# A change to a kernel

A Trainium2 kernel in raw Bass. Each change is traced through the code before it is run; then its result is given, and at the end why.

## The inputs

From the reference program:

~~~python
D_MODEL = 1024
BATCH = 1
SEQ = 2048
DEPTH = 1
HEAD_DIM = 64
GLA_HEADS = 4
GLA_DK = 32
GLA_DV = 64
GLA_RANK = 16
GLA_TAU = 16.0
GLA_CHUNK = 64
DSA_HEADS = 4
IDX_HEADS = 8
IDX_DIM = 64
DSA_TOPK_MAX = 256
Q_BLOCK = 128
SWA_HEADS = 8
SWA_KV_HEADS = 2
SWA_GROUP = SWA_HEADS // SWA_KV_HEADS
WINDOW = 128
D_MIX = GLA_HEADS * GLA_DV + DSA_HEADS * HEAD_DIM + SWA_HEADS * HEAD_DIM
REL_BUCKETS = 32
REL_MAX_DIST = 128
BIAS_HEADS = DSA_HEADS + SWA_HEADS
N_GROUPS = 4
EXPERTS_PER_GROUP = 8
N_EXPERTS = N_GROUPS * EXPERTS_PER_GROUP
TOP_K_IN_GROUP = 2
D_EXPERT = 512
EXPERT_BLOCK = 128
PLE_DIM = 256
EPS = 1e-6
IN_SPLITS = (
    GLA_HEADS * GLA_DK, GLA_HEADS * GLA_DK, GLA_HEADS * GLA_DV, GLA_HEADS * GLA_DV, GLA_RANK,
    DSA_HEADS * HEAD_DIM, HEAD_DIM, HEAD_DIM, IDX_HEADS * IDX_DIM, IDX_DIM, IDX_HEADS,
    SWA_HEADS * HEAD_DIM, SWA_KV_HEADS * HEAD_DIM, SWA_KV_HEADS * HEAD_DIM,
)
D_IN = sum(IN_SPLITS)
_drawn_inputs = setup_inputs
def setup_inputs(seed: int = 0) -> dict:
    key = jax.random.key(seed)
    ks = jax.random.split(key, 24)
    f32 = jnp.float32
    def nrm(k, shape, scale):
        return jax.random.normal(k, shape, f32) * scale
    return {
        'x': nrm(ks[0], (BATCH, SEQ, D_MODEL), 1.0),
        'p': nrm(ks[1], (DEPTH, BATCH, SEQ, PLE_DIM), 1.0),
        'rel_bias': nrm(ks[2], (REL_BUCKETS, BIAS_HEADS), 0.5),
        'g_mix': 1.0 + nrm(ks[3], (DEPTH, D_MODEL), 0.05),
        'w_in': nrm(ks[4], (DEPTH, D_MODEL, D_IN), D_MODEL ** -0.5),
        'gla_w_alpha': nrm(ks[5], (DEPTH, GLA_RANK, GLA_HEADS * GLA_DK), GLA_RANK ** -0.5),
        'gla_b_alpha': nrm(ks[6], (DEPTH, GLA_HEADS * GLA_DK), 0.1),
        'gla_g_norm': 1.0 + nrm(ks[7], (DEPTH, GLA_DV), 0.05),
        'swa_sinks': nrm(ks[8], (DEPTH, SWA_HEADS), 0.5),
        'w_out': nrm(ks[9], (DEPTH, D_MIX, D_MODEL), D_MIX ** -0.5),
        'g_ffn': 1.0 + nrm(ks[10], (DEPTH, D_MODEL), 0.05),
        'w_router_group': nrm(ks[11], (DEPTH, D_MODEL, N_GROUPS), D_MODEL ** -0.5),
        'b_router_group': nrm(ks[12], (DEPTH, N_GROUPS), 0.01),
        'w_router_expert': nrm(ks[13], (DEPTH, D_MODEL, N_EXPERTS), D_MODEL ** -0.5),
        'b_router_expert': nrm(ks[14], (DEPTH, N_EXPERTS), 0.01),
        'w_expert_gate': nrm(ks[15], (DEPTH, N_EXPERTS, D_MODEL, D_EXPERT), D_MODEL ** -0.5),
        'w_expert_up': nrm(ks[16], (DEPTH, N_EXPERTS, D_MODEL, D_EXPERT), D_MODEL ** -0.5),
        'w_expert_down': nrm(ks[17], (DEPTH, N_EXPERTS, D_EXPERT, D_MODEL), D_EXPERT ** -0.5),
        'w_ple': nrm(ks[18], (DEPTH, PLE_DIM, D_MODEL), PLE_DIM ** -0.5),
        'g_ple': 1.0 + nrm(ks[19], (DEPTH, D_MODEL), 0.05),
        'w_ple_gate': nrm(ks[20], (DEPTH, D_MODEL, D_MODEL), D_MODEL ** -0.5),
        'g_final': 1.0 + nrm(ks[21], (D_MODEL,), 0.05),
    }
def setup_inputs(seed=0):
    import zlib
    import numpy as np
    out = dict(_drawn_inputs(seed))
    spreads = {}
    factors = {'swa_sinks': 25.567, 'b_router_group': 4.235, 'b_router_expert': 4.846}
    for name, (base, spread) in spreads.items():
        noise = np.random.default_rng([zlib.crc32(name.encode()), seed]).standard_normal(out[name].shape)
        drawn = base * np.exp(spread * noise) if base else spread * noise
        out[name] = __import__('jax').numpy.asarray(drawn.astype(out[name].dtype))
    for name, factor in factors.items():
        out[name] = (out[name] * factor).astype(out[name].dtype)
    return out
~~~

## The kernel

This version passes the check below. Parts that the changes do not touch are left out, as marked.

~~~python
from contextlib import ExitStack
import numpy as np
import concourse.bass as bass
from concourse import mybir
F32 = mybir.dt.float32
BF16 = mybir.dt.bfloat16
F32R = mybir.dt.float32r
I32 = mybir.dt.int32
F16 = mybir.dt.float16
U8 = mybir.dt.uint8
ALU = mybir.AluOpType
ACT = mybir.ActivationFunctionType
AX = mybir.AxisListType.X
ts = bass.ts
P = 128
L = 2048
# ... lines 17 to 19 left out
CH = 512
# ... lines 21 to 29 left out
TOPK = 256
# ... lines 31 to 33 left out
NG, EPG, NE, FE = 4, 8, 32, 512
# ... lines 35 to 65 left out
SCORED = list(range(2, NT))
GROUPS = [(2, 3), (4, 5, 6, 7), (8, 9, 10, 11), (12, 13, 14, 15)]
GROUP_OF = {j: g for g, js in enumerate(GROUPS) for j in js}
LOW = 12
NRELU = 3
# ... lines 71 to 77 stand in the diff
    return P * (j + 1)
def chunks(j):
    return [(c, min(c + CH, width(j))) for c in range(0, width(j), CH)]
def scores_of(S_low, S_high, j):
    tile, first = (S_low, SCORED[0]) if j < LOW else (S_high, LOW)
    at = sum(width(i) for i in range(first, j))
    return tile[:, at:at + width(j)]
def project_and_select(nc, outer, keep, home, x, g_mix, w_in, rel_bias, proj_f, proj_t, mask_dram, bias_rows, ident, ident_ready, layer_in, w_ple, e_dram, e_squares, prefetch):
    early, body = ExitStack(), ExitStack()
    with body as ctx:
        def sb(name, shape, dt=F32, stack=ctx):
            return stack.enter_context(nc.sbuf_tensor("p1_" + name, shape, dt))
        used = []
        def sem(name):
            used.append(nc.alloc_semaphore("p1_" + name))
            return used[-1]
# ... lines 94 to 96 left out
        S_low = sb("S_low", [P, sum(width(j) for j in SCORED if j < LOW)])
# ... lines 98 to 101 left out
        S_high = sb("S_high", [P, sum(width(j) for j in range(LOW, NT))])
# ... lines 103 to 108 left out
        relu = sb("relu", [P, NRELU, 2, CH])
        above, equal = sb("above", [P, L], U8), sb("equal", [P, L], U8)
        rank = sb("rank", [P, L], F16)
        sign_of = rank[:, :].bitcast(U8).rearrange("p (c n) -> p c n", c=2)
        tri, tri_big = sb("tri", [P, P]), sb("tri_big", [P, P])
        hidden_first = sb("hidden_first", [P, 2 * P], U8)
        gain = sb("gain", [P, KD])
        ss, rs = sb("ss", [P, NT]), sb("rs", [P, NT])
# ... lines 117 to 123 stand in the diff
        rows_a, rows_s = sb("rows_a", [AH, 384]), sb("rows_s", [SH, 384])
        psX = ctx.enter_context(nc.psum_tensor("p1_psX", [P, 2, CH], F32))
        psP = ctx.enter_context(nc.psum_tensor("p1_psP", [P, 2, CH], F32))
        psI = ctx.enter_context(nc.psum_tensor("p1_psI", [P, NI, 2, CH], F32))
        lower = psX[:, 0, 0:4].bitcast(I32)
# ... lines 129 to 134 left out
        pool_set = sem("pool_set")
# ... lines 136 to 138 left out
        stored = [sem(f"stored{b}") for b in range(NSTAGE)]
        sv_stored = [sem(f"sv_stored{b}") for b in range(2)]
        w_ready = sem("w_ready")
        qI_loaded = [sem(f"qI_loaded{b}") for b in range(2)]
        rel_done, relu_done, weighed = sem("rel_done"), sem("relu_done"), sem("weighed")
# ... lines 144 to 153 stand in the diff
        e_done, e_squared, e_copied = sem("e_done"), sem("e_squared"), sem("e_copied")
        e_stored = [sem(f"e_stored{b}") for b in range(NSLOT)]
        products = []
        for c in range(NCH):
            products += [("f", m, c) for m in range(5)] + [("t", 512, 200, c * TPC + t) for t in range(TPC)]
# ... lines 159 to 162 left out
        place = {p[:3] if p[0] == "f" else (p[1], p[3]): i for i, p in enumerate(products)}
        through, n = {}, 0
        for i, p in enumerate(products):
# ... lines 166 to 174 left out
        for j in SCORED:
# ... lines 176 to 178 left out
        NREL = n
        pieces = [(j, i, ci) for j in SCORED for i in range(IP) for ci in range(len(chunks(j)))]
# ... lines 181 to 189 left out
        order = [("Q", 0), ("Q", 1), ("X", 0), ("X", 1), first(0, 0), first(1, 0), ("Q", 2), first(2, 0), first(3, 0), first(4, 0), ("X", 2)]
        order += [narrow(t) for t in range(4)] + [("Q", 3), first(0, 1), first(1, 1), ("X", 3)] + [first(m, 1) for m in (2, 3, 4)]
        done = 0
        for t in range(4, 8):
            order += [narrow(t)] + [("R", done + i) for i in range(2)]
            done += 2
        for i in range(place["f", 0, 2], len(products)):
            there = [j for j in SCORED if place[512, j // TPC * TPC + TPC - 1] + 1 <= i]
            upto = min(first_rel[there[-1], IP - 1] + len(chunks(there[-1])), done + 5)
# ... lines 199 to 206 stand in the diff
            masked, flips, counted, out = {}, {}, {}, []
            steps = [(g, b) for g in range(len(GROUPS)) for b in range(NBITS, -2, -1)]
            next_step = 0
            def on_pe(k):
                nonlocal pe_at, next_pe
                while next_pe <= k:
                    kind, i = order[next_pe]
# ... lines 214 to 218 left out
                    elif kind == "R":
                        j, _, ci = pieces[i]
                        c0, c1 = chunks(j)[ci]
                        pe_at = max(pe_at, act_done.get(("R", i - NI), 0.0)) + 0.2 + 0.9 * (c1 - c0) / CH
                    pe_done[order[next_pe]] = pe_at
                    next_pe += 1
            def on_dve():
                nonlocal dve_at, next_step
                while next_step < len(steps):
                    g, b = steps[next_step]
                    js = GROUPS[g]
# ... lines 230 to 244 stand in the diff
            ahead, k = list(helped), 0
            while k < len(order) or ahead:
                on_dve()
                ready = flips.get(ahead[0], 1e9) if ahead else 1e9
                if k < len(order) and order[k][0] in "XQ":
                    if order[k][0] == "Q":
                        act_at += 5.0
                        out.append(order[k])
                    k += 1
                    continue
                if k < len(order):
                    on_pe(k)
                    kind, i = order[k]
                    item = pe_done[order[k]]
                    if kind == "R" and i >= NRELU:
                        item = max(item, masked["piece", i - NRELU])
                else:
# ... lines 262 to 268 stand in the diff
                assert item < 1e9
                act_at = max(act_at, item)
                if kind == "M":
                    act_at += 0.65 if products[i][0] == "f" else 0.45
                    act_done["M", i] = act_at
                else:
                    j, h, ci = pieces[i]
                    c0, c1 = chunks(j)[ci]
                    act_at += 0.15 + 0.85 * (c1 - c0) / CH
                    act_done["R", i] = act_at
                    act_at += 0.1 + 1.2 * (c1 - c0) / CH
                    pool_at = max(pool_at, act_at + 0.2) + 2 * (0.25 + 1.05 * (c1 - c0) / CH)
                    masked["piece", i] = pool_at
                    if h == IP - 1 and ci == len(chunks(j)) - 1:
                        pool_at += 0.6
                        masked[j] = pool_at
                out.append(order[k])
                k += 1
            on_dve()
            assert next_step == len(steps)
            return out, pe_at, act_at, dve_at
        act_order, *ends = deal()
        assert [o for o in act_order if o[0] != "C"] == [o for o in order if o[0] != "X"]
        block = ctx.enter_context(nc.Block())
        @block.sync
        def _(sp):
# ... lines 295 to 323 left out
            for i, p in enumerate(products):
# ... lines 325 to 352 left out
                if i == len(products) - 8:
                    sp.wait_ge(rel_done, NREL)
                    sp.wait_ge(summed, NREL)
# ... lines 356 to 364 left out
        def _(pool):
            pool.memset(ident[:, :], 0.0).then_inc(ident_ready, 1)
            pool.wait_ge(ident_ready, 1)
            pool.affine_select(out=ident[:, :], in_=ident[:, :], compare_op=ALU.not_equal, fill=1.0, base=0,
                               pattern=[[-1, P]], channel_multiplier=1).then_inc(ident_ready, 1)
# ... lines 370 to 378 stand in the diff
                pool.wait_ge(rs_done, 2 * t + 1)
                pool.tensor_tensor(rs[:, t:t + 1], ss[:, t:t + 1], half[:, :], ALU.pow).then_inc(rs_done, 1)
# ... lines 381 to 394 stand in the diff
                inverse_root(t)
            def weigh_ready(c):
                pool.wait_ge(small_done, TPC * (c + 1))
                w = small[:, TPC * c:TPC * (c + 1), HD:HD + IH]
                pool.tensor_scalar(w, w, IH ** -0.5 * HD ** -0.5, None, ALU.mult).then_inc(w_ready, 1)
            def load_qI(j):
                n = j - SCORED[0]
# ... lines 402 to 408 left out
            def add(j, i, ci):
                n = first_rel[j, i] + ci
                c0, c1 = chunks(j)[ci]
                dst = scores_of(S_low, S_high, j)[:, c0:c1]
                pool.wait_ge(weighed, 2 * n + 1)
                if i == 0:
                    pool.engine_nop().then_inc(half_summed, 1)
                else:
                    pool.wait_ge(summed, n + 1 - len(chunks(j)))
                    pool.tensor_tensor(dst, dst, relu[:, n % NRELU, 0, 0:c1 - c0], ALU.add).then_inc(half_summed, 1)
                pool.wait_ge(weighed, 2 * n + 2)
                pool.wait_ge(half_summed, n + 1)
                pool.tensor_tensor(dst, dst, relu[:, n % NRELU, 1, 0:c1 - c0], ALU.add).then_inc(summed, 1)
# ... lines 422 to 434 left out
            for j in SCORED:
# ... lines 436 to 442 left out
                pool.wait_ge(summed, first_rel[j, IP - 1] + len(chunks(j)))
                diag = scores_of(S_low, S_high, j)[:, width(j) - P:width(j)]
                pool.tensor_tensor(diag, tri_big[:, :], diag, ALU.add).then_inc(S_masked, 1)
            for b in range(2):
                pool.wait_ge(qI_loaded[b], 16 * len(SCORED) // 2)
            for j in SCORED:
                pool.wait_ge(chosen, j - SCORED[0] + 1)
                pool.dma_start(mask_dram[j, :, 0:width(j)], scores_of(S_low, S_high, j).bitcast(U8)[:, 0:width(j)]).then_inc(mask_stored, 16)
            pool.wait_ge(mask_stored, 16 * NT)
        @block.scalar
        def _(act):
            def square(t):
                act.wait_ge(x_loaded[t % NX], 16 * (t // NX + 1))
                act.wait_ge(squared, t)
                act.activation(relu[:, 0, :, :].rearrange("p a d -> p (a d)"), xt[:, t % NX, :], ACT.Square, scale=D ** -0.5,
                               accum_out=ss[:, t:t + 1]).then_inc(squared, 1)
# ... lines 459 to 476 left out
            def relu_of(n):
# ... lines 478 to 480 left out
                if n >= NRELU:
                    act.wait_ge(summed, n + 1 - NRELU)
                else:
                    act.wait_ge(squared, NT)
                act.activation(relu[:, n % NRELU, :, 0:c1 - c0], psI[:, n % NI, :, 0:c1 - c0], ACT.Relu).then_inc(relu_done, 1)
            def weigh(n):
# ... lines 487 to 490 left out
                if n == first_rel[LOW, 0]:
                    act.wait_ge(mm_done, FIRST_N)
                act.wait_ge(relu_done, n + 1)
                for half in range(2):
                    src = relu[:, n % NRELU, half, 0:c1 - c0]
                    dst = scores_of(S_low, S_high, j)[:, c0:c1] if (i, half) == (0, 0) else src
                    h = HD + 2 * i + half
# ... lines 498 to 517 stand in the diff
                        square(t)
                elif kind == "M":
                    copy(i)
                elif kind == "R":
                    if act_order[at - 1][0] != "R":
                        relu_of(i)
                    if act_order[at + 1][0] == "R":
# ... lines 525 to 531 left out
            def result(i):
# ... lines 533 to 537 left out
                act.activation(dst, ps, ACT.Square, scale=D ** -0.5, accum_out=e_squares[:, t:t + 1]).then_inc(e_squared, 1)
# ... lines 539 to 550 left out
        def _(pe):
# ... lines 552 to 560 left out
            def product(i):
# ... lines 562 to 564 left out
                if p[0] == "f":
                    m, c = p[1], p[2]
                    n = sum(w for _, w in tiles[m][1])
# ... lines 568 to 592 left out
            def rel(n):
# ... lines 594 to 596 left out
                if (i, ci) == (0, 0):
                    pe.wait_ge(qI_loaded[b % 2], 16 * (b // 2 + 1))
                    pe.wait_ge(copied, place["f", 0, (width(j) - 1) // CH] + 1)
# ... lines 600 to 629 left out
            pe.wait_ge(relu_done, NREL)
# ... lines 631 to 636 left out
        def _(dve):
            steps = 0
            def chain(ins):
                nonlocal steps
                ins.then_inc(step, 1)
                steps += 1
                return steps
            def scale(t):
# ... lines 645 to 653 left out
            scale(0)
            for t in range(NT):
                if t + 1 < NT:
                    scale(t + 1)
                copy_x(t)
            def count(jj, j, value):
                W = width(j)
                return dve.tensor_scalar((above, equal)[jj % 2][:, 0:W], scores_of(S_low, S_high, j), value, None,
                                         ALU.is_ge, ALU.add, accum_out=cnt[:, jj:jj + 1])
            def search(g):
                n = len(GROUPS[g])
                for j in GROUPS[g]:
                    dve.wait_ge(S_masked, j - SCORED[0] + 1)
                for jj, j in enumerate(GROUPS[g]):
                    if jj >= 2:
                        dve.wait_ge(step, steps - 1)
                    at = chain(count(jj, j, 0.0))
                dve.wait_ge(step, at)
                at = chain(dve.tensor_scalar(lower[:, 0:n], cnt[:, 0:n], float(TOPK), -1.0, ALU.is_lt, ALU.mult))
                dve.wait_ge(step, at)
                turned_bits = g * (NBITS + 1) + 1
                dve.tensor_scalar(flip[:, 0:n], lower[:, 0:n], 1 << (NBITS - 1), None, ALU.bitwise_xor).then_inc(flipped, 1)
                dve.wait_ge(flipped, turned_bits)
                for b in range(NBITS - 1, -1, -1):
                    own = 2 if (g, b) in turns else n
                    for jj, j in enumerate(GROUPS[g][0:own]):
                        if jj >= 2:
# ... lines 681 to 689 stand in the diff
                                             op0=ALU.bitwise_xor, op1=ALU.bitwise_xor).then_inc(flipped, 1)
                    dve.wait_ge(flipped, turned_bits)
            def settle(g):
                v = flip[:, 2:4]
                side, up, low, high, carried, change = (ints[:, i, :] for i in range(6))
                for jj in (2, 3):
                    W = width(GROUPS[g][jj])
                    at = chain(dve.tensor_scalar((above, equal)[jj % 2][:, 0:W], scores_of(S_low, S_high, GROUPS[g][jj]), flip[:, jj:jj + 1].bitcast(F32), None,
                                                 ALU.is_gt, ALU.add, accum_out=cnt[:, jj:jj + 1]))
                at = chain(dve.tensor_scalar(side, v, 31, None, ALU.arith_shift_right))
                dve.wait_ge(step, at)
                at = chain(dve.tensor_tensor(up, v, side, ALU.bitwise_xor))
                dve.wait_ge(step, at)
                chain(dve.tensor_scalar(low, up, 0xFFFF, None, ALU.bitwise_and))
                at = chain(dve.tensor_scalar(high, up, 16, None, ALU.logical_shift_right))
                dve.wait_ge(step, at)
                at = chain(dve.tensor_scalar(low, low, 1.0, None, ALU.add))
                dve.wait_ge(step, at)
                at = chain(dve.scalar_tensor_tensor(out=carried, in0=low, scalar=65536.0, in1=high, op0=ALU.is_ge, op1=ALU.add))
                dve.wait_ge(step, at)
                at = chain(dve.tensor_scalar(low, low, 0xFFFF, None, ALU.bitwise_and))
                dve.wait_ge(step, at)
                at = chain(dve.tensor_scalar(high, carried, 16, None, ALU.logical_shift_left))
                dve.wait_ge(step, at)
                at = chain(dve.tensor_tensor(high, high, low, ALU.bitwise_or))
                dve.wait_ge(step, at)
                chain(dve.tensor_tensor(change, high, up, ALU.bitwise_xor))
                at = chain(dve.tensor_scalar(side, cnt[:, 2:4], float(TOPK), -1.0, ALU.is_ge, ALU.mult))
                dve.wait_ge(step, at)
                at = chain(dve.tensor_tensor(change, change, side, ALU.bitwise_and))
# ... lines 720 to 725 stand in the diff
                    s = scores_of(S_low, S_high, j)
                    v = flip[:, jj:jj + 1].bitcast(F32)
                    chain(dve.tensor_scalar(equal[:, 0:W], s, v, None, ALU.is_equal))
                    at = chain(dve.tensor_scalar(above[:, 0:W], s, v, None, ALU.is_gt, ALU.add, accum_out=need[:, 0:1]))
                    dve.wait_ge(step, at)
                    chain(dve.tensor_scalar(need[:, 1:2], need[:, 0:1], -1.0, float(TOPK), ALU.mult, ALU.add))
                    at = chain(dve.tensor_tensor_scan(rank[:, 0:W], equal[:, 0:W], equal[:, 0:W], 0.0, ALU.add, ALU.bypass))
                    dve.wait_ge(step, at)
                    at = chain(dve.scalar_tensor_tensor(out=equal[:, 0:W], in0=rank[:, 0:W], scalar=need[:, 1:2], in1=equal[:, 0:W], op0=ALU.is_le, op1=ALU.mult))
# ... lines 735 to 745 stand in the diff
def row_broadcast(ap, n):
    return bass.AP(ap.tensor, ap.offset, [[0, P], [1, n]])
def mixer_home(nc, outer, home):
    at = 0
    def view(n, *shape):
# ... lines 751 to 758 left out
    def sem(name):
        return outer.enter_context(nc.semaphore("p2_" + name))
# ... lines 761 to 765 left out
    assert at <= KD * L
# ... lines 767 to 803 left out
def mixers(nc, outer, used, kA, small, loads, mask_dram, o_dram, y_dram, ident):
    with ExitStack() as ctx:
        def sb(name, shape, dt=F32):
            return ctx.enter_context(nc.sbuf_tensor("p2_" + name, shape, dt))
        held = []
        def sem(name):
            held.append(nc.alloc_semaphore("p2_" + name))
            return held[-1]
# ... lines 812 to 855 left out
        psX = ctx.enter_context(nc.psum_tensor("p2_psX", [P, NX, CH], F32))
# ... lines 857 to 917 left out
        for p in range(NT):
# ... lines 919 to 925 left out
            order = []
# ... lines 927 to 970 left out
        def _(sp):
            def load_mask(i):
                j = ORDER[i]
                sp.dma_start(mask[:, i % 2, 0:width(j)], mask_dram[j, :, 0:width(j)]).then_inc(mask_loaded[i % 2], 16)
# ... lines 975 to 1095 left out
        def _(act):
            def scale_qA(i):
                act.wait_ge(qA_loaded[i % 2], 16 * (i // 2 + 1))
                act.activation(qA[:, i % 2, :, :], qA[:, i % 2, :, :], ACT.Copy, scale=HD ** -0.5).then_inc(qA_scaled, 1)
            def scale_qS(n):
                act.wait_ge(qS_loaded[n % 2], 32 * (n // 2 + 1))
                act.activation(qS[:, n % 2, :, :], qS[:, n % 2, :, :], ACT.Copy, scale=HD ** -0.5).then_inc(qS_scaled, 1)
            scale_qA(0)
            scale_qS(0)
            for item in items:
                kind = item[0]
                if kind == "E":
                    u, h = item[1], item[2]
                    at, i = divmod(u, AP2)
                    W = width(block_of(u))
# ... lines 1111 to 1113 left out
                    act.activation(logits[:, u % 2, h, 0:W], logits[:, u % 2, h, 0:W], ACT.Exp, bias=top[:, u % 4, 1, h:h + 1],
                                   accum_out=den[:, at % 2, 2 * i + h:2 * i + h + 1]).then_inc(exp_done, 1)
# ... lines 1116 to 1131 left out
                elif kind == "e":
                    n, k = item[1], item[2]
                    act.wait_ge(w_neg, n + 1)
                    for h in (2 * k, 2 * k + 1):
                        act.activation(lg[:, n % 2, h, :], lg[:, n % 2, h, :], ACT.Exp, bias=stats[:, n % 2, 2, h:h + 1],
                                       accum_out=stats[:, n % 2, 4, h:h + 1]).then_inc(w_exp, 1)
# ... lines 1138 to 1153 left out
                elif kind == "g":
# ... lines 1155 to 1157 left out
                    if i == 0:
                        act.wait_ge(g_loaded[b], 48 * (r // 2 + 1))
                        act.activation(gq[:, b, :], gq[:, b, :], ACT.Copy, scale=GK ** -0.5).then_inc(g_acted, 1)
                    elif i == 1:
                        act.wait_ge(g_step, 7 * r + 1)
                        act.activation(qd[:, b, :], qd[:, b, :], ACT.Exp, scale=-1.0).then_inc(g_acted, 1)
                        act.wait_ge(g_acted, done + 2)
                        act.activation(qd[:, b, :], qd[:, b, :], ACT.Ln, bias=1.0).then_inc(g_acted, 1)
# ... lines 1166 to 1328 left out
        def _(dve):
# ... lines 1330 to 1336 left out
            for item in items:
                kind = item[0]
                if kind == "Q":
                    u, ci = item[1], item[2]
                    at, i = divmod(u, AP2)
                    W = width(block_of(u))
# ... lines 1343 to 1350 left out
                    if c1 == W:
# ... lines 1352 to 1359 left out
                        dve.tensor_reduce(top[:, u % 4, 0, :], dst[:, :, 0:W], AX, ALU.max).then_inc(top_done, 1)
# ... lines 1361 to 1376 left out
                elif kind == "q":
# ... lines 1378 to 1386 left out
                    if n == 0:
                        for a in (2 * part, 2 * part + 1):
                            heads = lambda t: t.rearrange("p (g a) k -> p g a k", g=SKV)[:, :, a, first:KEYS]
                            ins = dve.tensor_tensor(heads(lg[:, 0, :, :]), psL[:, :, (a % 2) * KEYS + first:(a % 2 + 1) * KEYS], heads(nearW[:, :, :]), ALU.add)
# ... lines 1391 to 1488 left out
def mix_weights(nc, outer, ctx):
# ... lines 1490 to 1493 left out
    return w, wr, br, gain, [outer.enter_context(nc.semaphore(f"p5_w_loaded{k}")) for k in range(KD)], outer.enter_context(nc.semaphore("p5_gain_loaded")), outer.enter_context(nc.semaphore("p5_r_loaded"))
# ... lines 1495 to 1497 left out
    _, wr, br, gain, _, gain_loaded, r_loaded = weights
# ... lines 1499 to 1503 left out
def mix(nc, outer, used, o_dram, x, weights, h_dram, f_dram, ident, router, load_slice, load_rest):
    with ExitStack() as ctx:
        def sb(name, shape, dt=F32):
            return ctx.enter_context(nc.sbuf_tensor("p5_" + name, shape, dt))
        def sem(name):
            return outer.enter_context(nc.semaphore("p5_" + name))
# ... lines 1510 to 1630 left out
        def _(act):
# ... lines 1632 to 1637 left out
            def square(t):
                act.wait_ge(h_done, 2 * t + 2)
                act.wait_ge(squared, t)
                act.activation(junk[:, :], h[:, t % NB, :], ACT.Square, scale=D ** -0.5, accum_out=ss[:, t:t + 1]).then_inc(squared, 1)
# ... lines 1642 to 1699 left out
def route(nc, outer, router, slots, gates, rows, blocks, ident, prefetch, p, w_ple, room, e_dram, e_squares, f_dram, xb, x_loaded):
    with ExitStack() as ctx:
        def sb(name, shape, dt=F32):
            return ctx.enter_context(nc.sbuf_tensor("p6_" + name, shape, dt))
        def sem(name):
            return outer.enter_context(nc.semaphore("p6_" + name))
        BIG = 64.0
        LAST = NT - EARLY
        NBX = NBLK + 2
# ... lines 1709 to 1711 left out
        before = sb("before", [P, P])
# ... lines 1713 to 1729 left out
        full, order = sb("full", [P, NE]), sb("order", [P, NE])
# ... lines 1731 to 1748 left out
        step = sem("step")
# ... lines 1750 to 1765 left out
        def _(pool):
# ... lines 1767 to 1773 left out
            pool.affine_select(out=before[:, :], in_=before[:, :], compare_op=ALU.is_gt, fill=0.0, base=0, pattern=[[1, P]], channel_multiplier=-1).then_inc(made, 1)
            for par in range(2):
                pool.wait_ge(step, SLOTS_AT)
# ... lines 1777 to 1779 left out
        def _(act):
# ... lines 1781 to 1785 left out
            def result(t):
# ... lines 1787 to 1790 left out
                act.activation(emb[:, u % 4, :], psE[:, t % 2, :, :].rearrange("p a n -> p (a n)"), ACT.Square, scale=D ** -0.5,
                               accum_out=e_squares[:, t:t + 1]).then_inc(e_squared, 1)
# ... lines 1793 to 1796 left out
            act.wait_ge(step, 2)
            act.activation(vg[:, :, :], vg[:, :, :], ACT.Exp).then_inc(acted, 1)
            for t in range(OWN, LAST):
# ... lines 1800 to 1802 left out
                if t == OWN + RANKED_AT:
                    act.wait_ge(step, R_AT)
# ... lines 1805 to 1810 left out
        def _(pe):
# ... lines 1812 to 1830 left out
            for t in range(OWN, LAST):
# ... lines 1832 to 1834 left out
                if t == OWN + RANKED_AT:
                    pe.wait_ge(made, 7)
                    pe.wait_ge(step, BOTH_AT)
# ... lines 1838 to 1840 left out
                if t - OWN in PLACED_BESIDE:
                    c = PLACED_BESIDE.index(t - OWN)
                    pe.wait_ge(step, PLACED_AT[c])
# ... lines 1844 to 1847 left out
        def _(dve):
            n = 0
            def after(ins):
                nonlocal n
                ins.then_inc(step, 1)
                n += 1
                dve.wait_ge(step, n)
# ... lines 1855 to 1951 left out
def expert_weights(nc, outer, low, wd):
    gu_loaded = [[outer.enter_context(nc.semaphore(f"p7_{name}_loaded{par}")) for par in range(2)] for name in ("gate", "up")]
    return low, wd, gu_loaded, outer.enter_context(nc.semaphore("p7_d_loaded"))
def load_gate_up(sp, weights, m, e, par, w):
    low, _, gu_loaded, _ = weights
    sp.dma_start(low[:, par, m, :, :].bitcast(F32), w[0, bass.ds(e, 1), :, :].rearrange("a (k p) f -> p (a k) f", p=P)).then_inc(gu_loaded[m][par], 16)
def load_down(sp, weights, e, par, w):
    _, wd, _, d_loaded = weights
    sp.dma_start(wd[:, par, :, :], w[0, bass.ds(e, 1), :, :].rearrange("a (k p) f -> p (a k) f", p=P)).then_inc(d_loaded, 16)
def first_gathers(nc, outer, ctx, router):
    slots = router[:, :, :].rearrange("p j e -> p (j e)")[:, 0:NBLK + 2].bitcast(I32)
    xb = ctx.enter_context(nc.sbuf_tensor("p7_xb", [P, 2, D], F32))
    return slots, xb, [outer.enter_context(nc.semaphore(f"p7_x_loaded{b}")) for b in range(2)]
def experts(nc, outer, f_dram, weights, w_gate, w_up, w_down, gathers, y_dram, blocks, ident, load_next, load_tail, wg, wg_high, wg_loaded):
    with ExitStack() as ctx:
        def sb(name, shape, dt=F32):
            return ctx.enter_context(nc.sbuf_tensor("p7_" + name, shape, dt))
        def sem(name):
            return outer.enter_context(nc.semaphore("p7_" + name))
        KF = FE // P
        HK = KD // 2
        NBX = NBLK + 2
# ... lines 1974 to 1984 left out
        psX = ctx.enter_context(nc.psum_tensor("p7_psX", [P, 2, CH], F32))
# ... lines 1986 to 2004 left out
        def _(sp):
            sp.wait_ge(d_loaded, 16)
            load_down(sp, weights, 1, 1, w_down)
            for e in range(2, NE):
                used = sp.value_load(blocks[0:1, NBX + 1 + e:NBX + 2 + e], min_val=0, max_val=NBLK)
                which = sp.value_load(blocks[0:1, NBX + 3 + NE + e:NBX + 4 + NE + e], min_val=0, max_val=NE - 1)
# ... lines 2011 to 2047 left out
        def _(pool):
            def load_slots(b, par):
                pool.tensor_copy(slot[:, par:par + 1], slots[:, bass.ds(b, 1)]).then_inc(slot_set[par], 1)
            def gather(b, par, it, turns, carried):
                pool.wait_ge(slot_set[par], it)
                pool.wait_ge(turned, turns)
# ... lines 2054 to 2218 left out
def finish_weights(nc, outer, ctx):
    def sem(name):
        return outer.enter_context(nc.semaphore("p8_" + name))
    def sb(name, shape, dt=F32):
        return ctx.enter_context(nc.sbuf_tensor(name, [P, *shape], dt))
# ... lines 2224 to 2234 left out
    (wg, first_h, _, _), (w_loaded, h_loaded, _) = weights
# ... lines 2236 to 2239 left out
    wp, ptail, gp, _, _, _ = tail_places(weights)
    _, (w_loaded, h_loaded, tail_loaded) = weights
# ... lines 2242 to 2247 left out
def finish(nc, outer, h_dram, y_dram, rows, gates, e_dram, e_squares, weights, blocks, g_final, out, ident):
    with ExitStack() as ctx:
        def sb(name, shape, dt=F32):
            return ctx.enter_context(nc.sbuf_tensor("p8_" + name, shape, dt))
        def sem(name):
            return outer.enter_context(nc.semaphore("p8_" + name))
        NS = 3
        (wg, first_h, low_gu, _), (_, h_loaded0, _) = weights
# ... lines 2256 to 2382 left out
        def _(act):
# ... lines 2384 to 2388 left out
            def embedded(i):
                act.wait_ge(own_done, i + 1)
                ps = (psE[:, :, :], psG[:, 0, :, :])[i % 2].rearrange("p a n -> p (a n)")
                act.activation(e[:, i, :], ps, ACT.Square, scale=D ** -0.5, accum_out=e_squares[:, i:i + 1]).then_inc(own_squared, 1)
# ... lines 2393 to 2406 left out
            def square(t):
                act.wait_ge(gated, 2 * t + 2)
                act.wait_ge(squared, t)
                act.activation(junk, hs[:, t % NS, :], ACT.Square, scale=D ** -0.5, accum_out=ss[:, t:t + 1]).then_inc(squared, 1)
# ... lines 2411 to 2479 left out
def hybrid_block_kernel(nc, x, p, rel_bias, g_mix, w_in, gla_w_alpha, gla_b_alpha, gla_g_norm, swa_sinks, w_out, g_ffn,
# ... lines 2481 to 2483 left out
        return nc.dram_tensor(name, shape, dt, kind="Internal").ap()
# ... lines 2485 to 2493 left out
    with ExitStack() as outer:
        ident = outer.enter_context(nc.sbuf_tensor("ident", [P, P], F32))
# ... lines 2496 to 2498 left out
        e_squares = outer.enter_context(nc.sbuf_tensor("e_squares", [P, NT], F32))
        blocks = outer.enter_context(nc.sbuf_tensor("blocks", [P, NBLK + 5 + 2 * NE], I32))
        ident_ready = outer.enter_context(nc.semaphore("ident_ready"))
        with ExitStack() as keep:
            home = keep.enter_context(nc.sbuf_tensor("home", [P, KD * L], F32))
            loads = MixerLoads(*mixer_home(nc, outer, home), proj_f, proj_t, bias_rows, swa_sinks, gla_w_alpha, gla_b_alpha, gla_g_norm)
            chosen, used = project_and_select(nc, outer, keep, home, x, g_mix, w_in, rel_bias, proj_f, proj_t, mask_dram, bias_rows, ident, ident_ready, p, w_ple, e_dram, e_squares, loads.ahead)
# ... lines 2506 to 2547 left out
~~~

## The check

Each version is built for the chip and then run in the instruction-level simulator with its race detector on. The run must end, and the outputs must be finite and agree with the reference within bounds. A version can fail by a data race, a semaphore race, a deadlock, NaN or inf, wrong values, a read of memory that it has not written, or a refusal by the build. The simulator fills memory that was never written with NaN and refuses most reads of bytes that still belong to an earlier tile.

## Change 1, to the kernel above

~~~diff
--- before.py
+++ after.py
@@ -71,7 +71,7 @@
 IP = IH // 2
 NBITS = 31
 HELP_FROM = (-1, -1, 15, 30)
-SEARCH_AT, LEAN = 155.0, 0.3
+SEARCH_AT, LEAN, COUNT = 155.0, 0.3, 0.18
 W_END, G_END = 0.97, 0.95
 ORDER = [2, 6, 10, 14, 15, 13, 12, 11, 9, 8, 7, 5, 4, 3, 1, 0]
 def width(j):
@@ -117,7 +117,7 @@
         half, eps = sb("half", [P, 1]), sb("eps", [P, 1])
         flip = sb("flip", [P, 4], I32)
         cnt = sb("cnt", [P, 4])
-        signs, half_width = sb("signs", [P, 2]), sb("half_width", [P, 6])
+        signs, sums = sb("signs", [P, 2]), sb("sums", [P, 4])
         ints = sb("ints", [P, 6, 2], I32)
         need = sb("need", [P, 2])
         raw_a, raw_s = sb("raw_a", [AH, NB_BUCKETS]), sb("raw_s", [SH, NB_BUCKETS])
@@ -144,10 +144,15 @@
         half_summed, summed = sem("half_summed"), sem("summed")
         S_masked = sem("S_masked")
         chosen, mask_stored = sem("chosen"), sem("mask_stored")
+        settled, told = sem("settled"), sem("told")
         step = sem("step")
         flipped, sensed = sem("flipped"), sem("sensed")
         wp = kI[:, :].rearrange("p (k n) -> p k n", k=KP)
         pt = relu[:, 0:2, :, :].rearrange("p b a n -> p (b a n)")[:, 0:EARLY * PLE].rearrange("p (j n) -> p j n", n=PLE)
+        def side_of(j):
+            if j >= LOW:
+                return scores_of(S_low, S_high, j - 4).bitcast(F16)[:, 0:width(j)]
+            return relu[:, :, :, :].rearrange("p b a n -> p (b a n)").bitcast(F16)[:, (j - 8) * 3 * CH:(j - 8) * 3 * CH + width(j)]
         pT = relu[:, 2, 0, :].rearrange("p (b k t) -> p b k t", b=2, k=KP)
         emb = ring[:, :, :, :].rearrange("p s k n -> p s (k n)")
         p_loaded, p_turned, pT_done = sem("p_loaded"), sem("p_turned"), sem("pT_done")
@@ -199,8 +204,11 @@
             order += [("M", i)] + [("R", r) for r in range(done, upto)]
             done = upto
         assert done == NREL and [i for k, i in order if k == "M"] == list(range(len(products)))
-        helped = [(g, b) for g in range(len(GROUPS)) for b in range(HELP_FROM[g], -1, -1)]
-        turns = {which: i for i, which in enumerate(helped)}
+        SHARED = [g for g in range(len(GROUPS)) if HELP_FROM[g] >= 0]
+        helped = [(g, b) for g in SHARED for b in range(HELP_FROM[g], -2, -1)]
+        turns = {which: i for i, which in enumerate(w for w in helped if w[1] >= 0)}
+        LATE = [j for g in SHARED for j in GROUPS[g]]
+        late = {j: i for i, j in enumerate(LATE)}
         def deal():
             pe_at, pe_done, act_done = 0.0, {}, {}
             next_pe, act_at, pool_at, dve_at = 0, 25.0, 0.0, SEARCH_AT
@@ -230,15 +238,17 @@
                     if b == NBITS:
                         if any(j not in masked for j in js):
                             return
-                        dve_at = max([dve_at] + [masked[j] for j in js]) + sum(0.24 + 0.00107 * width(j) for j in js) + 0.55
+                        dve_at = max([dve_at] + [masked[j] for j in js]) + sum(COUNT + 0.00104 * width(j) for j in js) + 0.55
                     elif b >= 0:
                         shared = (g, b) in turns
                         if shared and (g, b) not in counted:
                             return
-                        dve_at += sum(0.24 + 0.00107 * width(j) for j in (js[0:2] if shared else js))
+                        dve_at += sum(COUNT + 0.00104 * width(j) for j in (js[0:2] if shared else js))
                         dve_at = max(dve_at, counted.get((g, b), 0.0)) + 0.55
+                        if b == 0 and HELP_FROM[g] >= 0:
+                            dve_at += 2.5 + 0.5 + 0.00214 * width(js[3])
                     else:
-                        dve_at += sum(0.9 + 0.00625 * width(j) for j in js) + (2.5 + 0.5 + 0.00214 * width(js[3]) if HELP_FROM[g] >= 0 else 0.0)
+                        dve_at += sum((1.4 + 0.0037 * width(j)) if HELP_FROM[g] >= 0 else (0.9 + 0.00625 * width(j)) for j in js)
                     if b >= 0:
                         flips[g, b - 1] = dve_at
                     next_step += 1
@@ -262,7 +272,8 @@
                     item = 1e9
                 if max(ready, act_at) <= item + LEAN and ready < 1e9:
                     g, b = ahead.pop(0)
-                    act_at = max(act_at, ready) + 0.5 + sum(0.35 + 0.00085 * width(j) for j in GROUPS[g][2:])
+                    assert b >= 0 or all(kind != "R" for kind, _ in order[k:])
+                    act_at = max(act_at, ready) + 0.4 + sum((0.28 + 0.0008 * width(j)) for j in GROUPS[g][2 if b >= 0 else 0:])
                     counted[g, b] = act_at + 0.1
                     out.append(("C", (g, b)))
                     continue
@@ -370,9 +381,6 @@
             pool.memset(half[:, :], -0.5).then_inc(pool_set, 1)
             pool.memset(eps[:, :], EPS).then_inc(pool_set, 1)
             pool.wait_ge(pool_set, 2)
-            for g in range(1, 4):
-                for c in range(2):
-                    pool.memset(half_width[:, 2 * g - 2 + c:2 * g - 1 + c], (width(GROUPS[g][2 + c]) + 1) / 2).then_inc(pool_set, 1)
             def inverse_root(t):
                 pool.wait_ge(squared, t + 1)
                 pool.tensor_tensor(ss[:, t:t + 1], ss[:, t:t + 1], eps[:, :], ALU.add).then_inc(rs_done, 1)
@@ -381,14 +389,14 @@
             for t in range(8):
                 inverse_root(t)
             pool.memset(tri[:, :], 0.0).then_inc(pool_set, 1)
-            pool.wait_ge(pool_set, 9)
+            pool.wait_ge(pool_set, 3)
             pool.affine_select(out=tri[:, :], in_=tri[:, :], compare_op=ALU.is_ge, fill=-1.0, base=0,
                                pattern=[[-1, P]], channel_multiplier=1).then_inc(pool_set, 1)
-            pool.wait_ge(pool_set, 10)
+            pool.wait_ge(pool_set, 4)
             pool.tensor_scalar(tri_big[:, :], tri[:, :], -NEG, None, ALU.mult).then_inc(pool_set, 1)
             pool.memset(hidden_first[:, 0:P], 0.0).then_inc(pool_set, 1)
             pool.tensor_scalar(hidden_first[:, P:2 * P], tri[:, :], -1.0, None, ALU.mult).then_inc(pool_set, 1)
-            pool.wait_ge(pool_set, 13)
+            pool.wait_ge(pool_set, 7)
             pool.dma_start(mask_dram[0, :, 0:P], hidden_first[:, P:2 * P]).then_inc(mask_stored, 16)
             pool.dma_start(mask_dram[1, :, 0:2 * P], hidden_first[:, :]).then_inc(mask_stored, 16)
             for t in range(8, NT):
@@ -498,20 +506,26 @@
                     act.activation(dst, src, ACT.Copy, scale=small[:, j, h:h + 1]).then_inc(weighed, 1)
             def sense(g, b):
                 k = turns[g, b]
-                if k == 0:
-                    act.wait_ge(pool_set, 8)
                 act.wait_ge(flipped, g * (NBITS + 1) + NBITS - b)
+                act.wait_ge(sensed, 2 * k)
                 for c in range(2):
                     j = GROUPS[g][2 + c]
-                    act.wait_ge(sensed, 4 * k)
                     act.activation(sign_of[:, c, 0:width(j)], scores_of(S_low, S_high, j), ACT.Sign, scale=-1.0, bias=flip[:, 2 + c:3 + c].bitcast(F32),
                                    accum_out=signs[:, c:c + 1]).then_inc(sensed, 1)
-                for c in range(2):
-                    act.wait_ge(sensed, 4 * k + 1 + c)
-                    act.activation(cnt[:, 2 + c:3 + c], signs[:, c:c + 1], ACT.Identity, scale=-0.5,
-                                   bias=half_width[:, 2 * g - 2 + c:2 * g - 1 + c]).then_inc(sensed, 1)
+            def tell(g):
+                at = SHARED.index(g)
+                act.wait_ge(settled, at + 1)
+                if at == 0:
+                    act.wait_ge(summed, NREL)
+                else:
+                    act.wait_ge(mask_stored, 16 * (2 + LOW - SCORED[0]))
+                for jj, j in enumerate(GROUPS[g]):
+                    act.activation(side_of(j), scores_of(S_low, S_high, j), ACT.Sign, scale=-1.0, bias=flip[:, jj:jj + 1].bitcast(F32),
+                                   accum_out=sums[:, jj:jj + 1]).then_inc(told, 1)
             for at, (kind, i) in enumerate(act_order):
-                if kind == "C":
+                if kind == "C" and i[1] < 0:
+                    tell(i[0])
+                elif kind == "C":
                     sense(*i)
                 elif kind == "Q":
                     for t in range(i * TPC, (i + 1) * TPC):
@@ -681,9 +695,11 @@
                             dve.wait_ge(step, steps - 1)
                         at = chain(count(jj, j, flip[:, jj:jj + 1].bitcast(F32)))
                     dve.wait_ge(step, at)
-                    if own < n:
-                        dve.wait_ge(sensed, 4 * turns[g, b] + 4)
-                    at = chain(dve.tensor_scalar(lower[:, 0:n], cnt[:, 0:n], float(TOPK), float(1 << b), ALU.is_lt, ALU.mult))
+                    at = chain(dve.tensor_scalar(lower[:, 0:own], cnt[:, 0:own], float(TOPK), float(1 << b), ALU.is_lt, ALU.mult))
+                    for c in range(n - own):
+                        dve.wait_ge(sensed, 2 * turns[g, b] + c + 1)
+                        at = chain(dve.tensor_scalar(lower[:, own + c:own + c + 1], signs[:, c:c + 1], float(width(GROUPS[g][own + c]) + 1 - 2 * TOPK), float(1 << b),
+                                                     ALU.is_gt, ALU.mult))
                     dve.wait_ge(step, at)
                     turned_bits += 1
                     dve.scalar_tensor_tensor(out=flip[:, 0:n], in0=lower[:, 0:n], scalar=(1 << b) >> 1, in1=flip[:, 0:n],
@@ -720,6 +736,7 @@
                 dve.wait_ge(step, at)
                 at = chain(dve.tensor_tensor(v, v, change, ALU.bitwise_xor))
                 dve.wait_ge(step, at)
+                dve.engine_nop().then_inc(settled, 1)
             def select(g):
                 for jj, j in enumerate(GROUPS[g]):
                     W = width(j)
@@ -735,11 +752,31 @@
                     dve.wait_ge(step, at)
                     dve.scalar_tensor_tensor(out=s.bitcast(U8)[:, 0:W], in0=s, scalar=v, in1=equal[:, 0:W], op0=ALU.is_le, op1=ALU.subtract).then_inc(chosen, 1)
                     dve.wait_ge(chosen, j - SCORED[0] + 1)
+            def pick(g):
+                for jj, j in enumerate(GROUPS[g]):
+                    W = width(j)
+                    s = scores_of(S_low, S_high, j)
+                    v = flip[:, jj:jj + 1].bitcast(F32)
+                    ties = equal[:, 0:W]
+                    at = chain(dve.tensor_scalar(ties, s, v, None, ALU.is_equal))
+                    dve.wait_ge(step, at)
+                    at = chain(dve.tensor_tensor_scan(rank[:, 0:W], ties, ties, 0.0, ALU.add, ALU.bypass))
+                    dve.wait_ge(step, at)
+                    dve.wait_ge(told, late[j] + 1)
+                    at = chain(dve.tensor_scalar(need[:, 0:1], rank[:, W - 1:W], sums[:, jj:jj + 1], 0.5, ALU.add, ALU.mult))
+                    dve.wait_ge(step, at)
+                    at = chain(dve.tensor_scalar(need[:, 1:2], need[:, 0:1], float(TOPK - W // 2), None, ALU.add))
+                    dve.wait_ge(step, at)
+                    dve.scalar_tensor_tensor(out=s.bitcast(U8)[:, 0:W], in0=rank[:, 0:W], scalar=need[:, 1:2], in1=side_of(j),
+                                             op0=ALU.is_le, op1=ALU.is_le).then_inc(chosen, 1)
+                    dve.wait_ge(chosen, j - SCORED[0] + 1)
             for g in range(len(GROUPS)):
                 search(g)
                 if HELP_FROM[g] >= 0:
                     settle(g)
-                select(g)
+                    pick(g)
+                else:
+                    select(g)
     return (kA, small), used
 def toeplitz(bias_rows, h0, n):
     return bass.AP(bias_rows.tensor, bias_rows.offset + h0 * P * 384 + 127, [[383, P], [P * 384, n], [1, 256]])
~~~

### Trace

1. Hunks in order.
   - Constants: adds `COUNT`.
   - Tiles: `half_width` [P,6] becomes `sums` [P,4].
   - Semaphores: adds `settled` and `told`, plus `side_of(j)`, a view into `relu` or into older scores.
   - Tables: `SHARED`, `helped` (now with b = -1), `turns`, `LATE`, `late`.
   - `deal`: new costs, one assert, and ("C",(g,-1)) items.
   - Pool: six memsets go and the `pool_set` waits are renumbered.
   - ACT: `sense` shrinks to two increments and `tell` is added.
   - DVE: the per-bit test reads `signs` directly, an `engine_nop` increments `settled`, and `pick` replaces `select` for shared groups.

2. Pool counts. Memsets of `half` and `eps` give 2, the `tri` memset 3, the affine select 4, `tri_big` 5, and the two `hidden_first` writes 6 and 7. The waits 3, 4 and 7 match. ACT's old wait on 8 is removed with its operand. Pool waits outside the printed lines are not known. Closed on what is printed.

3. `sense` and the bit test. With Sign(v - s), `signs` = less - greater = W - eq - 2·greater. The old test was -0.5·signs + (W+1)/2 < 256, which is signs > W + 1 - 512. The new constant is `width + 1 - 2 * TOPK`, the same test. For j = 10 (W = 1408) the threshold is 897.
   `sensed`: k = 0 gives 1 and 2; k = 1 waits for 2 and gives 3 and 4; the last turn is k = 46, since there are 16 + 31 = 47 turns, and gives 93 and 94. DVE waits for 2k+1 and 2k+2. ScalarE's queue is strict FIFO and is the only incrementer.
   Could `signs` be overwritten before DVE reads it? The next `sense` waits on `flipped`, which is incremented only after `dve.wait_ge(step, at)` covers both `lower` writes. Closed. `lower` stays a 4-byte PSUM destination for VectorE, and each new op has one SBUF tensor input.

4. `pick` arithmetic. rank[W-1] = eq, so need0 = (eq + less - greater)/2 = W/2 - greater, and need1 = 256 - greater. The final op is (rank <= need) <= side.
   - s > v: side is -1, result 0.
   - Kept tie: 1 <= 0, result 0.
   - Dropped tie: 0 <= 0, result 1.
   - s < v: side is 1, result 1.
   This equals the mask from `select`. F16 represents whole numbers up to 2048 exactly. Values agree.

5. `tell` for group 3. `side_of(12)` lies in the scores of j = 8: 1664·2 = 3328 bytes against 1152·4 = 4608. For j = 15, 4096 bytes against 6144. The wait is 16·(2+10) = 192, the first twelve mask stores. Could store 12 supply part of that count? Its `chosen` comes after `told` for j = 12, which follows this wait. No.
   DVE overwrites scores j only after `told` reaches `late[j] + 1`, so ACT's read of those scores is over. Flip columns are next rewritten after `pick`. Closed.

6. `rank` is also `sign_of`. The first `sense` of group 3 waits for `flipped` >= 97, which DVE reaches only after `pick(2)` has waited on `chosen`. The scan in `pick` follows every `sensed` wait of its own group. Closed.

7. `tell` for group 2 writes `relu`. Bounds: `relu` holds 3·2·512 = 3072 F32, or 6144 F16. Starts are 0, 1536, 3072 and 4608, and j = 11 ends at 4608 + 1536 = 6144. In bounds. Rel pieces: the assert leaves no "R" after it and `act.wait_ge(summed, NREL)` ends Pool's reads. So the rel use of `relu` is over.

8. Who else holds bytes of `relu`? `pt = relu[:, 0:2, :, :]...` holds rows of `p`, and `pT = relu[:, 2, 0, :]` holds their transposes.
   In F32 words `side_of(8)` covers 0 to 575, `side_of(9)` 768 to 1407 and `side_of(10)` 1536 to 2239. `pt` starts at word 0 with EARLY·256 words, so it meets at least `side_of(8)`. `pT` covers 2048 to 2559 and meets `side_of(10)` and `side_of(11)`.

9. Does something order the `pt` load against `tell(2)`? SP, at `i == len(products) - 8`, has `sp.wait_ge(rel_done, NREL)` and `sp.wait_ge(summed, NREL)`. Those release `kI` (which is `wp`) and `relu` (which is `pt`). The load instructions themselves fall in left-out lines, but the pair of waits fits exactly those two reused buffers.
   `tell(2)` waits for `settled` >= 1 and `summed` >= NREL. Neither `p_loaded` nor `p_turned` appears in it. Both writers are thus released by the same `summed` value, and the diff leaves SP untouched. The DMA may land before, during or after the Sign writes.

10. Could the rows of `p` already have been consumed? DVE's printed tail has no transpose copy, and ACT's `result` is defined only after the `act_order` loop, where `tell` runs. PE goes on to its tail after `pe.wait_ge(relu_done, NREL)`, and nothing printed ties PE's reads of `pt` to `tell`. Even early reads would need an edge to ACT.
    A hidden SP wait on late `chosen` values could order it, but that would hold the last product stores behind the search; no printed line suggests it.

11. The `pT` half is safer. ACT's tail comes after group 3's `sense` items, and those wait until `pick(2)` has read `side_of(10)` and `side_of(11)`. Only the `pt` half is exposed.

12. Forecast. Counts, tie arithmetic and the group 3 space hold. The fault met first is the unordered pair on `relu[:, 0:2]`: the load of `p` into `pt` against `tell(2)` writing `side_of(8)` and its neighbours. The race detector should report it before corrupted embedding values reach an output. The remaining uncertainty is the left-out SP lines.

Verdict before the run: it fails with a data race (chance of passing: 24 in 100).

### Result

The version passed the check. It also gave the right result on a Trainium2 chip.

## Why change 1 passed

A near version failed with a data race:

~~~text
RaceCondition: Single-core race (core 0)
WRITE(p1_S_low) without proper synchronization with prior op READ(p1_S_low) that updates p1_mask_stored to 144, but this WRITE only waited on p1_mask_stored >= 32. The prior op is SDMA packets on SWDGE queue 0 (qPoolDynamic) engines 0,1,2,3,4,5,6,7,8,9,10,11,12,13,14,15 (#22 on engine 0).
Prior Instruction I-1483 :  PL DMACopy wait:S[p1_chosen]>=7 out=[dt.uint8@mask_dram_set+2097152:[[2048, 128], [1, 1152]]] in=[dt.uint8@p1_S_low_set+16896:[[38400, 128], [1, 1152]]] queue=qPoolDynamic mode=Copy oob_is_err=True cce_op=AluOpType.bypass single_packet=False ant_dge_precooked=False  update:S[p1_mask_stored]+=16
[cut]
~~~

From that version to this one:

~~~diff
--- before.py
+++ after.py
@@ -518,4 +518,6 @@
                 if at == 0:
                     act.wait_ge(summed, NREL)
+                else:
+                    act.wait_ge(mask_stored, 16 * (2 + LOW - SCORED[0]))
                 for jj, j in enumerate(GROUPS[g]):
                     act.activation(side_of(j), scores_of(S_low, S_high, j), ACT.Sign, scale=-1.0, bias=flip[:, jj:jj + 1].bitcast(F32),
~~~

The easiest break is reuse of old scores as sign buffers. For `j >= LOW`, `side_of(j)` is the scores of `j - 4`, so `tell(3)` writes over blocks 8 to 11 of `S_low`, from which Pool's DMAs still read the masks. The line that holds it is `act.wait_ge(mask_stored, 16 * (2 + LOW - SCORED[0]))`, 16·12 = 192: the stores of blocks 0 and 1, then of 2 to 11.

`settled` only shows that DVE has written those masks, not that a DMA has read them. The near version lacks exactly this wait. In its message the prior READ starts at byte 16896 = 4·4224, the scores of j = 8, with 1152 columns; it waits for `p1_chosen` >= 7 and brings `p1_mask_stored` to 144 = 16·9. The racing WRITE had only 32 behind it. The message does not print the writer, but it is likely the Sign of block 12.

Rule, from the Trainium skill's DMA page: only the full completion increment shows that a DMA is done. In group 3, `told`, `settled` and `chosen` protect `sums`, `flip` and the scores. For group 2, `act.wait_ge(summed, NREL)` ends Pool's reads of `relu`. What orders the later loads into `pt` is not printed; the run found no race.

The trace in hindsight. Step 9 went wrong. It says the load instructions "fall in left-out lines" and then takes them as issued just behind `sp.wait_ge(summed, NREL)`, because the pair of waits "fits exactly". Those waits show a lower bound only; where the loads stand, and what else they wait for, was assumed. Step 10 then used "nothing printed ties" as if it were evidence of no edge, and step 12 made this the first fault. The printed code supports an overlap of addresses between `pt` and `side_of(8)`, not an unordered pair, and the result refutes the race. Step 11 likewise assumes that the writes of `pT` come in ACT's tail; no printed line shows them.

Step 5 reached the real risk and closed it correctly with 192. The counts in steps 2, 3 and 6 (7; 47 turns; 97) and the tie arithmetic in step 4 recount correctly.

To carry over. When a change reuses a buffer that DMAs read, count the completion increments up to the last such DMA, check that no later DMA can supply part of that count, and let the new writer wait for that total or come behind an engine that has waited for it; a semaphore that says the data was produced does not cover the DMA's read. An address overlap alone is not a race until both accesses and their waits are in view.
